# A change to a kernel

A Trainium2 kernel in raw Bass. Each change is traced through the code before it is run; then its result is given, and at the end why.

## The inputs

From the reference program:

~~~python
D_MODEL = 1024
BATCH = 1
SEQ = 2048
DEPTH = 1
DEC_BATCH = 1
DEC_SEQ = 64
PAST_LEN = 512
CHUNK = 64
Q_BLOCK = 128
MIX_WIDTH = D_MODEL
GLA_WIDTH = MIX_WIDTH // 2
GLA_HEADS = 4
GLA_DV = GLA_WIDTH // GLA_HEADS
GLA_DK = GLA_DV // 2
GLA_KEY = GLA_HEADS * GLA_DK
GATE_RANK = 16
GATE_NORM = 16.0
SB_WIDTH = MIX_WIDTH - GLA_WIDTH
SB_HEADS = 8
SB_HD = SB_WIDTH // SB_HEADS
D_FF = 4 * D_MODEL
EPS = 1e-6
SPLITS = (GLA_KEY, GLA_KEY, GLA_WIDTH, GLA_WIDTH, GATE_RANK, SB_WIDTH, SB_WIDTH, SB_WIDTH)
IN_COLS = sum(SPLITS)
SPLIT_IDX = [int(i) for i in np.cumsum(SPLITS)[:-1]]
kernel_name = 'gla_stickbreaking_hybrid_stream_step'
_drawn_inputs = setup_inputs
def setup_inputs(seed: int = 0) -> dict:
    key = jax.random.key(seed)
    ks = jax.random.split(key, 20)
    f32 = jnp.float32
    nrm = lambda k, s, sc: jax.random.normal(k, s, f32) * sc
    return {
        'x_prompt': nrm(ks[0], (BATCH, SEQ, D_MODEL), 1.0),
        'x_sample': nrm(ks[1], (DEC_BATCH, DEC_SEQ, D_MODEL), 1.0),
        'cache_sb_k': nrm(ks[2], (DEPTH, DEC_BATCH, PAST_LEN, SB_HEADS, SB_HD), 1.0),
        'cache_sb_v': nrm(ks[3], (DEPTH, DEC_BATCH, PAST_LEN, SB_HEADS, SB_HD), 1.0),
        'state_gla': nrm(ks[4], (DEPTH, DEC_BATCH, GLA_HEADS, GLA_DK, GLA_DV), 0.5),
        'norm1_g': 1.0 + nrm(ks[5], (DEPTH, D_MODEL), 0.02),
        'w_in': nrm(ks[6], (DEPTH, D_MODEL, IN_COLS), D_MODEL ** -0.5),
        'w_a2': nrm(ks[7], (DEPTH, GATE_RANK, GLA_KEY), GATE_RANK ** -0.5),
        'b_a2': nrm(ks[8], (DEPTH, GLA_KEY), 0.1),
        'q_norm_g': 1.0 + nrm(ks[9], (DEPTH, SB_HD), 0.02),
        'k_norm_g': 1.0 + nrm(ks[10], (DEPTH, SB_HD), 0.02),
        'gla_norm_g': 1.0 + nrm(ks[11], (DEPTH, GLA_DV), 0.02),
        'w_out': nrm(ks[12], (DEPTH, MIX_WIDTH, D_MODEL), MIX_WIDTH ** -0.5),
        'norm2_g': 1.0 + nrm(ks[13], (DEPTH, D_MODEL), 0.02),
        'w_up': nrm(ks[14], (DEPTH, D_MODEL, D_FF), D_MODEL ** -0.5),
        'w_down': nrm(ks[15], (DEPTH, D_FF, D_MODEL), D_FF ** -0.5),
    }
def setup_inputs(seed=0):
    import zlib
    import numpy as np
    out = dict(_drawn_inputs(seed))
    spreads = {}
    factors = {'q_norm_g': 52.858, 'gla_norm_g': 6.638, 'norm2_g': 3.265}
    for name, (base, spread) in spreads.items():
        noise = np.random.default_rng([zlib.crc32(name.encode()), seed]).standard_normal(out[name].shape)
        drawn = base * np.exp(spread * noise) if base else spread * noise
        out[name] = __import__('jax').numpy.asarray(drawn.astype(out[name].dtype))
    for name, factor in factors.items():
        out[name] = (out[name] * factor).astype(out[name].dtype)
    return out
~~~

## The kernel

This version passes the check below. Parts that the changes do not touch are left out, as marked.

~~~python
from collections import namedtuple
from contextlib import ExitStack
import concourse.bass as bass
from concourse import mybir
F32 = mybir.dt.float32
F32R = mybir.dt.float32r
ALU = mybir.AluOpType
ACT = mybir.ActivationFunctionType
AX = mybir.AxisListType
P = 128
D = 1024
KC = D // P
SEQ, DEC, PAST = 2048, 64, 512
TILES = SEQ // P + 1
ROWS = TILES * P
KEYS = SEQ + PAST + P
NEW_KEY_COL = SEQ + PAST
GLA_HEADS, DK, DV = 4, 64, 128
SB_HEADS, HD = 8, 64
RANK = 16
GATE_NORM = 16.0
D_FF = 4 * D
EPS = 1e-6
NEG = -(2.0 ** 100)
CHUNK = 64
LEVELS = (32, 16, 8, 4, 2, 1)
C_GQK, C_GV, C_GATE, C_ALR, C_SQ, C_SK, C_SV = 0, 512, 1024, 1536, 1552, 2064, 2576
G_QK, G_V, G_GATE, SB_Q, SB_K, SB_V = range(6)
GROUP_COLS = (C_GQK, C_GV, C_GATE, C_SQ, C_SK, C_SV)
NG = len(GROUP_COLS)
FULL_BLOCKS = 3
BT = 4
LAST_BT = TILES - FULL_BLOCKS * BT
NB = FULL_BLOCKS + 1
NTS = [BT] * FULL_BLOCKS + [LAST_BT]
ROWS_BEFORE = [sum(NTS[:b]) for b in range(NB + 1)]
NC = PAST // P
PAIRS = KC // 2
W_RING = 5
# ... lines 40 to 43 left out
DCOLS = (NL + 1) * P
SCOLS = NL * CHUNK + P
Use = namedtuple("Use", "at key by")
class Pool:
    def __init__(self, nc, tag):
        self.nc, self.tag, self.ctx, self.semaphores = nc, tag, ExitStack(), []
# ... lines 50 to 55 left out
            self.nc.all_engine_barrier()
        return done
    def sb(self, name, shape, dt=F32):
# ... lines 59 to 64 stand in the diff
    def sems(self, name, n):
        return [self.sem(f"{name}{i}") for i in range(n)]
    def block(self):
        return self.ctx.enter_context(self.nc.Block())
def raw(ap):
    return ap.bitcast(F32)
# ... lines 71 to 76 left out
class Streams:
    def __init__(self, *streams):
        self.streams = [[next(s), s] for s in streams]
    def to(self, pos):
# ... lines 81 to 89 left out
class Ring:
    def __init__(self, banks, uses):
        self.banks, self.uses = banks, sorted(uses)
        self.index = {u.key: k for k, u in enumerate(self.uses)}
        self.counts = {by: [sum(u.by == by for u in self.uses[:k + 1]) for k in range(len(self.uses))] for by in "AD"}
    def full(self, *key):
# ... lines 96 to 106 left out
class Front:
    def __init__(self):
        self.slots = [(b, g, j) for b in range(NB) for g in range(NG) for j in range(NTS[b])]
        self.number = {s: n for n, s in enumerate(self.slots)}
        self.end_all = len(self.slots) * SLOT
        self.items = [("c", t) for t in range(NC)] + [s for s in self.slots if s[1] in (SB_Q, SB_K)]
        self.item = {s: c for c, s in enumerate(self.items)}
        kept = [s for s in self.slots if s[1] not in (SB_Q, SB_K)]
        self.kept = {s: q for q, s in enumerate(kept)}
        by = {G_GATE: "D", SB_Q: "D", SB_K: "D", SB_V: "D"}
        self.pj = Ring(4, [Use(self.start(*s), s, by.get(s[1], "A")) for s in self.slots])
        tt = []
        for b in range(NB):
            for j in range(NTS[b]):
                if b == 0:
                    at = (-4.5e3, 3e3, 8.4e3, 13.8e3)[j]
                elif j < 3:
                    at = self.end(b - 1, SB_V, j + 1) + 20
                else:
                    at = self.end(b, 0, j - 3) + 20
                tt += [Use(at + a, ("x", b, j, a), "D") for a in range(2)]
                tt.append(Use(self.end(b, G_V, j) + 40, ("la", b, j, 0), "D"))
            for a in range(2):
                tt.append(Use(self.end(b, 0, 2 + a) + 60, ("alr", b, 0, a), "D"))
        for s in self.items:
            tt.append(Use(self.item_at(s) + 11000, ("t", self.item[s], 0, 0), "D"))
        self.tt = Ring(2, tt)
        self.p0, self.T = [], []
        first = [self.start(b, G_GATE, 1) for b in range(NB)] + [self.end_all]
        for b in range(NB):
            for j in range(NTS[b]):
                T = (first[b + 1] - first[b]) / NTS[b]
                self.p0.append(first[b] + j * T)
                self.T.append(T)
        order = (("pt", 0.0, "A"), ("pd00", 0.06, "A"), ("pd01", 0.06, "A"), ("pd10", 0.16, "A"), ("pd11", 0.16, "A"),
                 ("sc0", 0.38, "D"), ("sc1", 0.38, "D"), ("pu0", 0.50, "D"), ("pu1", 0.50, "D"),
                 ("sc2", 0.66, "D"), ("sc3", 0.66, "D"), ("po0", 0.92, "A"), ("po1", 0.92, "A"))
        self.gp = Ring(2, [Use(self.gla(t, x) + k, (name, t), by) for t in range(TILES) for k, (name, x, by) in enumerate(order)])
# ... lines 145 to 162 left out
def phase_front(nc, x, cache_k, cache_v, norm_g, w_in, w_a2, b_a2, qg, kg, ident, gla_g, state_in, sum_mats, end_mat, score_mask,
                qT, kT, vS, new_k, new_v, gqk, gv, sgate, la, mix, new_state):
    plan = Front()
    tiles = [(b, j) for b in range(NB) for j in range(NTS[b])]
    NW = NB * NG * PAIRS
    with Pool(nc, "fr") as m:
# ... lines 169 to 175 left out
        xh = m.sb("xh", [P, KC, LAST_BT * P], F32R)
        xl = m.sb("xl", [P, KC, LAST_BT * P], F32R)
# ... lines 178 to 221 left out
        tt = m.ps("tt", [P, 2, 512])
        gp = m.ps("gp", [P, 2, 512])
        s_c, s_cg, s_cl, s_cs = m.sem("consts"), m.sem("consts_gain"), m.sem("consts_gla"), m.sem("consts_set")
        s_x, s_sq, s_r1, s_rx, s_xn, s_xh = m.sems("x", 3), m.sem("sq"), m.sem("r1"), m.sem("rx"), m.sem("xn"), m.sem("xh")
# ... lines 226 to 228 left out
        s_tt, s_tta, s_ttd = m.sem("tt"), m.sem("tta"), m.sem("ttd")
# ... lines 230 to 258 left out
        def _(sp):
# ... lines 260 to 700 left out
        def _(dve):
# ... lines 702 to 730 left out
            def ranks():
                for b in range(NB):
                    half = NTS[b] * P // 2
# ... lines 734 to 831 left out
            def new_states():
                for t in range(TILES):
                    p = t % 2
                    for c in range(2):
# ... lines 836 to 844 left out
                        for a in range(2):
                            src = st[:, p, c, a]
# ... lines 847 to 853 left out
            def level_sums(pair, x):
                for t in range(TILES):
                    yield plan.gla(t, x)
                    for i in range(NL):
                        for e in range(2):
# ... lines 859 to 864 left out
                            part = sm[:, hd, i * CHUNK:(i + 1) * CHUNK].rearrange("p (n l) -> p n l", l=LEVELS[i])
# ... lines 866 to 876 left out
        def _(pool):
# ... lines 878 to 947 left out
MTS = [2, 4, 4, 4, 3]
MB = len(MTS)
MT = max(MTS)
W = MT * P
# ... lines 952 to 954 left out
FG = 256
FC = FG // P
NFG = D_FF // FG
OG = D // FG
UGENS, DGENS = OG // 2 + NFG, OG // 2 + NFG
BANKS = 4
MG = 3
UT = 4
# ... lines 963 to 972 left out
def attention_units(jobs):
    units = []
    for k, job in enumerate(jobs):
        for e, h in enumerate(job.heads):
            for i in range(0, 1 if job.sample else PROMPT[job.block], 2):
                pair = [(MTS[-1] - 1, job.keys)] if job.sample else [(i + d, FIRST[job.block] + i + d + 1) for d in range(2)]
                hi = pair[-1][1]
                while hi > 0:
                    lo = (hi - 1) // UT * UT
# ... lines 982 to 984 left out
                    hi = lo
# ... lines 986 to 989 left out
def value_loads(jobs, units):
    first, after = [], {}
# ... lines 992 to 1000 left out
        for e, lo, hi, at in parts:
# ... lines 1002 to 1008 left out
        for e, lo, hi, at in parts:
# ... lines 1010 to 1037 left out
        for part in range(1, len(up_banks(b, 0))):
# ... lines 1039 to 1048 left out
def on_u(kind, g, b=0):
    return (g + (b > 0)) % 2 == 1 if kind == "out" else g > 0 if kind == "up" else g == NFG - 1
def up_gen(kind, b, g):
    first = b * UGENS - (b > 0)
    if kind == "out":
        return first + g // 2
    if kind == "up":
        return first + OG // 2 + (b > 0) + g - 1
    return MB * UGENS - 1 if b == MB - 1 else (b + 1) * UGENS - 1 + OG // 2
def down_gen(kind, b, g):
    return b * DGENS + (g // 2 if kind == "out" else OG // 2 if kind == "up" else OG // 2 + 1 + g)
def up_cuts(b, g):
    n = TOKENS[b]
    if g == 0 and n > 2 * P:
        return [(0, 2 * P), (2 * P, n - 2 * P)]
    return [(0, n)] if n <= 512 else [(0, n // 2), (n // 2, n // 2)]
# ... lines 1065 to 1070 stand in the diff
    def __init__(self):
        self.use, self.start, self.end = {}, [], []
        self.u_end, self.d_end = [], []
        at = 0.0
        def bank(key, cost):
            self.use[key] = len(self.end)
            self.start.append(at)
            self.end.append(at + cost)
            return at + cost
        for kind, b, g, j in dense_order():
            if kind in ("mix", "hid"):
                for a in range(1 if kind == "mix" else 2):
                    at = bank((kind, b, j, a), 4 * T_TR)
            elif kind == "out":
                at = bank((kind, b, g, j), 3 * KC * T_256)
                if j == MTS[b] - 1:
                    (self.u_end if on_u(kind, g, b) else self.d_end).append(len(self.end))
            elif kind == "up" and g == 0:
                if j == 0 and b == 0:
                    at += CHAIN
                f, i = up_banks(b, g)[j]
                at = bank((kind, b, g, f, i), 3 * KC * (up_cuts(b, g)[i][1] / 2.4 + T_MM))
                if j == len(up_banks(b, g)) - 1:
                    self.d_end.append(len(self.end))
            elif kind == "up":
                for f in range(FC):
                    cost = 3 * KC * sum(n / 2.4 + T_MM for _, n in up_cuts(b, g))
                    for i, _ in enumerate(up_cuts(b, g)):
                        end = bank((kind, b, g, f, i), cost)
                    at = end
                self.u_end.append(len(self.end))
            else:
                for n in range(2):
                    at = bank((kind, b, g, j, n), 3 * FC * T_512)
                if j == MTS[b] - 1:
                    (self.u_end if on_u(kind, g, b) else self.d_end).append(len(self.end))
        self.total = at
        first = [self.start[self.use["mix", b, 0, 0]] for b in range(MB)]
        last = [self.end[self.use["mix", b, 1 if b else MTS[0] - 1, 0]] for b in range(MB)]
        self.region = [(-100e3, 0.0)] + [(last[b], first[b + 1]) for b in range(MB - 1)]
    def full(self, *key):
# ... lines 1112 to 1116 left out
def weave(plan, ranges, streams, parts):
    for b in range(MB):
        lo, hi = plan.region[b]
        first, n = ranges[b]
        slots = n + 5
        for i in range(slots):
            s = i - 1
            def unit(k):
                return first + s - k if 0 <= s - k < n else None
            for k, part in enumerate(parts):
# ... lines 1127 to 1134 stand in the diff
    ranges = []
    for b in range(MB):
        mine = [k for k, un in enumerate(units) if jobs[un.job].block == b]
        ranges.append((mine[0], len(mine)))
# ... lines 1139 to 1152 left out
    with Pool(nc, "st") as m:
# ... lines 1154 to 1168 left out
        ms = m.sb("ms", [P, KC // 2, W])
        mg = m.sb("mg", [P, MG, 512])
        xh = m.sb("xh", [P, KC, W], F32R)
        xl = m.sb("xl", [P, KC, W], F32R)
# ... lines 1173 to 1184 stand in the diff
        tp = m.ps("tp", [P, 512])
        po = m.ps("po", [P, 512])
        dp = m.ps("dp", [P, BANKS, 512])
        names = ("c", "cr", "cs", "z", "ab", "ex", "ln", "sp", "ss", "gt", "sc", "w", "tr", "wh", "wl", "pv", "oh", "of", "mh", "ml")
        (s_c, s_cr, s_cs, s_z, s_ab, s_ex, s_ln, s_sp, s_ss, s_gt, s_sc, s_w, s_tr, s_wh, s_wl, s_pv, s_oh, s_of, s_mh,
# ... lines 1190 to 1204 stand in the diff
            at = plan.done("out", b, OG - 1, j)
            if j >= 3:
                at = max(at, plan.done("hid", b, j - 3, 1))
            return min(at + after, plan.begun("hid", b, j, 0))
        def gen_start(end, i):
            return -60e3 if i == 0 else plan.end[end[i - 1] - 1]
        @block.sync
        def _(sp):
            sp.dma_start(idt[:], ident).then_inc(s_c, 16)
            sp.dma_start(dm, diag_mask).then_inc(s_c, 16)
            def load_kq(k):
# ... lines 1216 to 1221 left out
                def load(dst, src):
                    sp.dma_start(raw(dst).rearrange("p (e n) -> p e n", e=ne), src.rearrange("e p n -> p e n")).then_inc(s_kq[p], 16)
                load(kt[:, p, 0:ne * job.keys * P], kT[h0:h0 + ne, :, key0:key0 + job.keys * P])
                for half in range(2):
                    ps = slice(64 * half, 64 * half + 64)
                    load(qh[ps, p, 0:ne * nq], qT[h0:h0 + ne, 0:64, q0:q0 + nq])
                    load(ql[ps, p, 0:ne * nq], qT[h0:h0 + ne, 64:128, q0:q0 + nq])
            def load_v(k, e, lo, hi, at):
                job = jobs[k]
                key0 = SEQ if job.sample else 0
                slot = value_slot(jobs, k, e, lo)
# ... lines 1233 to 1268 stand in the diff
                        t = rows_before[b] + j
                        p = t % MG
                        if t < MG:
                            yield -70e3
                        else:
                            pb = max(i for i in range(MB) if rows_before[i] <= t - MG)
                            pj = t - MG - rows_before[pb]
                            yield plan.done("mix", pb, pj, 0)
                            sp.wait_ge(s_full, plan.full("mix", pb, pj, 0))
                        sp.dma_start(mg[:, p], rows(mix, t)).then_inc(s_mg[p], 16)
# ... lines 1279 to 1288 left out
            def row_stores():
                for b in range(MB):
                    for j in range(MTS[b]):
                        yield plan.done("down", b, NFG - 1, j, 1)
                        sp.wait_ge(s_fd, plan.full("down", b, NFG - 1, j, 1))
# ... lines 1294 to 1315 left out
        def _(pe):
# ... lines 1317 to 1343 left out
            def values(u):
                un = units[u]
                group = units[u - un.members + 1:u + 1]
                for at, count in sorted({value_need[un.job, un.e, un.lo + c] for c in range(un.n)}):
                    pe.wait_ge(s_v[at], count)
# ... lines 1349 to 1352 left out
                for k, (c, half) in enumerate(order):
                    cols = slice(sum(x.n <= c for x in group) * P, un.members * P)
                    slot = value_slot(jobs, un.job, un.e, un.lo + c)
# ... lines 1356 to 1358 left out
            def free(k):
                if k >= BANKS:
                    pe.wait_ge(s_fd, k - BANKS + 1)
            def mix_tile(b, j):
                t = rows_before[b] + j
                k = plan.use["mix", b, j, 0]
                yield plan.start[k]
                free(k)
                pe.wait_ge(s_mg[t % MG], 16 * (t // MG + 1))
# ... lines 1368 to 1373 stand in the diff
                free(k)
# ... lines 1375 to 1390 stand in the diff
                mm.then_inc(s_full, 1)
            def hid_tile(b, j):
                for a2 in range(2):
# ... lines 1394 to 1396 left out
                    if a2 == 0:
                        pe.wait_ge(s_hn, rows_before[b] + j + 1)
                    for c in range(4):
                        q = 4 * a2 + c
                        mm = pe.transpose(dp[:, k % BANKS, c * P:(c + 1) * P], hn[:, j % 3, q * P:(q + 1) * P], idt[:])
                    mm.then_inc(s_full, 1)
            def first_up_part(b, part):
                f, i = up_banks(b, 0)[part]
                at, size = up_cuts(b, 0)[i]
                k = plan.use["up", b, 0, f, i]
# ... lines 1407 to 1430 stand in the diff
                    n = 0
                    for q, (ww, xx) in enumerate(((hi, xh), (hi, xl), (lo, xh))):
# ... lines 1433 to 1438 stand in the diff
                                mm = pe.matmul(dp[:, k % BANKS, 0:size], ww[:, c, f * P:(f + 1) * P], xx[:, c, at:at + size],
                                               start=(q == 0 and c == 0), stop=(q == 2 and c == KC - 1))
                                if q == 2 and c == KC - 1:
                                    mm.then_inc(s_full, 1)
            def down_tile(b, gg, j):
                p = gg % 2
                for n in range(2):
# ... lines 1446 to 1464 stand in the diff
            def dense():
                for kind, b, gg, j in dense_order():
                    if kind == "mix":
                        yield from mix_tile(b, j)
                    elif kind == "out":
                        yield from out_tile(b, gg, j)
                    elif kind == "hid":
# ... lines 1472 to 1490 left out
        def _(act):
# ... lines 1492 to 1513 left out
            def transposed(u):
# ... lines 1515 to 1518 left out
                act.activation(wh[:, 0:un.n, un.side * P:(un.side + 1) * P],
                               tp[:, 0:un.n * P].rearrange("p (c k) -> p c k", k=P), ACT.Copy).then_inc(s_wh, 1)
            def output(u):
# ... lines 1522 to 1528 left out
                act.activation(ms[main:main + HD, un.h // 2, tile * P:(un.tile + 1) * P], po[other:other + HD, 0:un.members * P],
                               ACT.Copy).then_inc(s_oh, 1)
            def mixed_high():
                for b in range(MB):
                    for j in range(MTS[b]):
                        k = plan.use["mix", b, j, 0]
                        yield plan.end[k] + 1
                        act.wait_ge(s_full, k + 1)
                        if j == 0:
                            act.wait_ge(s_of, outs_done(b))
# ... lines 1539 to 1561 stand in the diff
                        for a2 in range(1 if kind == "mix" else 2):
                            k = plan.use[kind, b, j, a2]
                            yield plan.end[k]
                            act.wait_ge(s_full, k + 1)
                            act.activation(xh[:, 4 * a2:4 * a2 + 4, j * P:(j + 1) * P],
                                           dp[:, k % BANKS].rearrange("p (c k) -> p c k", k=P), ACT.Copy).then_inc(s_hi, 1)
            def squares():
                for b in range(MB):
                    for j in range(MTS[b]):
                        yield chain_start(b, j, 600.0)
                        act.wait_ge(s_fd, plan.full("out", b, OG - 1, j))
                        if j >= 3:
                            act.wait_ge(s_full, plan.full("hid", b, j - 3, 1))
                        elif b:
                            act.wait_ge(s_full, plan.full("hid", b - 1, MTS[b - 1] - 1, 1))
                        act.activation(hn[:, j % 3], ya[:, b % 2, j], ACT.Square, accum_out=ss[:, j % 3, 0:1]).then_inc(s_sq, 1)
            def hidden():
                for b in range(MB):
                    for gg in range(NFG):
                        for n, (f, i) in enumerate(up_banks(b, gg)):
# ... lines 1582 to 1585 left out
                            act.wait_ge(s_full, k + 1)
                            act.activation(u, u, ACT.Relu).then_inc(s_rl, 1)
# ... lines 1588 to 1608 left out
        def _(dve):
# ... lines 1610 to 1638 left out
            def transposed(u):
                un = units[u]
                dve.wait_ge(s_wh, u + 1)
                part = slice(un.side * P, (un.side + 1) * P)
                dve.tensor_tensor(wl[:, 0:un.n, part], tp[:, 0:un.n * P].rearrange("p (c k) -> p c k", k=P),
                                  raw(wh[:, 0:un.n, part]), ALU.subtract).then_inc(s_wl, 1)
            def output(u):
# ... lines 1646 to 1648 left out
                part = ms[main:main + HD, un.h // 2, tile * P:(un.tile + 1) * P]
# ... lines 1650 to 1670 left out
            def residuals():
                for b in range(MB):
                    for gg in range(OG):
                        for j in range(MTS[b]):
# ... lines 1675 to 1679 left out
                            part = ya[:, b % 2, j, gg * FG:(gg + 1) * FG]
# ... lines 1681 to 1703 left out
            def sums():
                for b in range(MB):
                    for gg in range(NFG):
                        for j in range(MTS[b]):
                            for n in range(2):
                                k = plan.use["down", b, gg, j, n]
                                yield plan.end[k]
                                dve.wait_ge(s_full, k + 1)
                                dve.wait_ge(s_fd, plan.full("down", b, gg - 1, j, n) if gg else plan.full("out", b, OG - 1, j))
                                part = ya[:, b % 2, j, n * 512:(n + 1) * 512]
                                dve.tensor_tensor(part, part, dp[:, k % BANKS], ALU.add).then_inc(s_fd, 1)
# ... lines 1715 to 1727 left out
        @block.gpsimd
        def _(pool):
# ... lines 1730 to 1746 stand in the diff
                        t = rows_before[b] + j
                        yield chain_start(b, j, 1700.0)
                        pool.wait_ge(s_cs, 3)
                        pool.wait_ge(s_sq, t + 1)
                        pool.tensor_scalar(ss[:, j % 3, 1:2], ss[:, j % 3, 0:1], 1.0 / D, EPS, ALU.mult, ALU.add).then_inc(s_msq, 1)
                        pool.wait_ge(s_msq, t + 1)
                        pool.tensor_tensor(ss[:, j % 3, 2:3], ss[:, j % 3, 1:2], half_pow[:], ALU.pow).then_inc(s_rs, 1)
# ... lines 1754 to 1758 left out
    for half in LEVELS:
# ... lines 1760 to 1769 left out
def layer(nc, x, ck, cv, state_in, norm1, w_in, w_a2, b_a2, qg, kg, gla_g, w_out, norm2, w_up, w_down,
          ident, diag_mask, sum_mats, end_mat, score_mask, y, new_k, new_v, new_state):
    def scratch(name, *shape):
        return nc.dram_tensor(name, shape, F32, kind="Internal").ap()
    qT = scratch("q_t", SB_HEADS, P, ROWS)
    kT = scratch("k_t", SB_HEADS, P, KEYS)
    vS = scratch("v_split", KEYS, SB_HEADS * 2 * HD)
# ... lines 1777 to 1785 stand in the diff
    from concourse import mybir as _mybir
    from concourse.bass_utils import run_bass_kernel_spmd as _run
    x = _np.concatenate([inputs["x_prompt"][0], inputs["x_sample"][0], _np.zeros((P - DEC, D), _np.float32)], 0)
    arrays = {"x": x, "cache_k": inputs["cache_sb_k"][0, 0], "cache_v": inputs["cache_sb_v"][0, 0].reshape(PAST, SB_HEADS * HD),
              "state_in": inputs["state_gla"][0, 0]}
    for name in ("norm1_g", "w_in", "w_a2", "b_a2", "q_norm_g", "k_norm_g", "gla_norm_g", "w_out", "norm2_g", "w_up", "w_down"):
# ... lines 1792 to 1800 left out
    args = [nc.dram_tensor(name, a.shape, _mybir.dt.from_np(a.dtype), kind="ExternalInput").ap() for name, a in arrays.items()]
    outs = {"y": (SEQ + DEC, D), "new_k": (SEQ + DEC, 512), "new_v": (SEQ + DEC, 512), "new_state": (2, GLA_HEADS, DK, DV)}
    for name, shape in outs.items():
        args.append(nc.dram_tensor(f"out_{name}", shape, F32, kind="ExternalOutput").ap())
# ... lines 1805 to 1811 left out
~~~

## The check

Each version is built for the chip and then run in the instruction-level simulator with its race detector on. The run must end, and the outputs must be finite and agree with the reference within bounds. A version can fail by a data race, a semaphore race, a deadlock, NaN or inf, wrong values, a read of memory that it has not written, or a refusal by the build. The simulator fills memory that was never written with NaN and refuses most reads of bytes that still belong to an earlier tile. The race detector takes semaphore waits and drains, with what follows from them, as order. Queue order serves between TensorE's matmuls and transposes, except in the row-tile case below; on another engine it does not order a compute instruction's write after an earlier compute instruction's read, whatever the distance. It also counts as data races, when nothing orders them, two engines on one PSUM bank and 32-partition quadrant, reads included; two matmuls from different row tiles of one tiling mode into one bank and quadrant; and two Pool instructions in which different Q7 cores both read or both write the same 16 partitions, the cores being counted from each operand's start partition. A wait on an engine's compute instruction covers its earlier compute instructions. Most reads of SBUF or PSUM bytes last written under another tensor's name are refused, padding included.

## Change 1, to the kernel above

~~~diff
--- before.py
+++ after.py
@@ -59,6 +59,10 @@
         return self.ctx.enter_context(self.nc.sbuf_tensor(f"{self.tag}_{name}", shape, dt))
     def ps(self, name, shape, dt=F32):
         return self.ctx.enter_context(self.nc.psum_tensor(f"{self.tag}_{name}", shape, dt))
+    def twice(self, name, shape):
+        with self.nc.sbuf_tensor(f"{self.tag}_{name}_raw", shape, F32) as plain:
+            pass
+        return plain, self.sb(name, shape, F32R)
     def sem(self, name):
         self.semaphores.append(self.nc.alloc_semaphore(f"{self.tag}_{name}"))
         return self.semaphores[-1]
@@ -1065,6 +1069,36 @@
 def up_banks(b, g):
     cuts = range(len(up_cuts(b, g)))
     return [(f, i) for i in cuts for f in range(FC)] if g == 0 else [(f, i) for f in range(FC) for i in cuts]
+def weight_gens(side):
+    gens = []
+    for b in range(MB + 1):
+        if side == "u":
+            gens += [] if b == MB else [("out", g) for g in range(OG) if on_u("out", g, b)]
+            gens += [("down", NFG - 1)] if b else []
+            gens += [] if b == MB else [("up", g) for g in range(1, NFG)]
+        elif b < MB:
+            gens += [("out", g) for g in range(OG) if not on_u("out", g, b)]
+            gens += [("up", 0)] + [("down", g) for g in range(NFG - 1)]
+    return gens
+class Weights:
+    def __init__(self, side, seen):
+        self.gens = weight_gens(side)
+        self.first, self.slot, self.count, self.over, self.splits = [], {}, {}, {}, [0]
+        held, loads = [], [0, 0, 0]
+        for i, gen in enumerate(self.gens):
+            first = gen not in seen and (gen[0] != "out" or on_u("out", gen[1]) == (side == "u"))
+            if first:
+                seen[gen] = side, i
+            self.first.append(first)
+            self.splits.append(self.splits[-1] + first)
+            for part in ("raw", "hi", "lo") if first else ("hi", "lo"):
+                n = len(held)
+                self.slot[i, part] = n % 3
+                self.over[i, part] = held[n - 3] if n >= 3 else None
+                held.append((i, part))
+                if part == "raw" or not first:
+                    loads[n % 3] += 1
+                    self.count[i, part] = 16 * loads[n % 3]
 CHAIN = 3000.0
 T_MM, T_256, T_512, T_TR = 13.0, 120.0, 227.0, 110.0
 class Plan:
@@ -1127,8 +1161,10 @@
                 part(unit)
                 streams.to(lo + (hi - lo) * (i + (k + 1) / len(parts)) / slots - 1.0)
     streams.to(plan.total + 1e9)
-def phase_stream(nc, qT, kT, vS, ident, diag_mask, mix, x, w_out, norm_g, w_up, w_down, y):
+def phase_stream(nc, qT, kT, vS, ident, diag_mask, mix, x, w_out, norm_g, w_up, w_down, w_split, y):
     plan = Plan()
+    first_use = {}
+    wts_u, wts_d = Weights("u", first_use), Weights("d", first_use)
     jobs = attention_jobs()
     units = attention_units(jobs)
     NU = len(units)
@@ -1173,12 +1209,8 @@
         ya = m.sb("ya", [P, 2, MT, D])
         hn = m.sb("hn", [P, 3, D])
         ss = m.sb("ss", [P, 3, 3])
-        ur = m.sb("ur", [P, KC, FG])
-        uh = m.sb("uh", [P, KC, FG], F32R)
-        ul = m.sb("ul", [P, KC, FG], F32R)
-        dr = m.sb("dr", [P, FC, D])
-        dh = m.sb("dh", [P, FC, D], F32R)
-        dl = m.sb("dl", [P, FC, D], F32R)
+        ru, wu = m.twice("wu", [P, 3, KC * FG])
+        rd, wd = m.twice("wd", [P, 3, KC * FG])
         th = m.sb("th", [P, 2, FC, W], F32R)
         tl = m.sb("tl", [P, 2, FC, W], F32R)
         z = m.ps("z", [P, 2, 512])
@@ -1190,15 +1222,16 @@
          s_ml) = [m.sem(n) for n in names]
         s_gb = m.sem("gb")
         s_kq, s_v = m.sems("kq", 2), m.sems("v", NK // UT)
-        names = ("full", "fd", "hi", "ur", "uh", "ul", "dr", "dh", "dl", "rl", "th", "sr", "sq", "msq", "rs", "hn")
-        (s_full, s_fd, s_hi, s_ur, s_uh, s_ul, s_dr, s_dh, s_dl, s_rl, s_th, s_sr, s_sq, s_msq, s_rs, s_hn) = [m.sem(n) for n in names]
+        names = ("full", "fd", "hi", "uh", "ul", "us", "dh", "dl", "ds", "rl", "th", "sr", "sq", "msq", "rs", "hn")
+        (s_full, s_fd, s_hi, s_uh, s_ul, s_us, s_dh, s_dl, s_ds, s_rl, s_th, s_sr, s_sq, s_msq, s_rs, s_hn) = [m.sem(n) for n in names]
+        s_u, s_d = m.sems("u", 3), m.sems("d", 3)
         s_mg, s_x, s_yo = m.sems("mg", MG), m.sems("x", MT), m.sems("yo", MT)
         block = m.block()
         rows_before = [sum(MTS[:b]) for b in range(MB + 1)]
         cuts_before = [[sum(FC * len(up_cuts(i, q)) for i in range(b) for q in range(NFG)) +
                         sum(FC * len(up_cuts(b, q)) for q in range(g)) for g in range(NFG)] for b in range(MB)]
-        uh2, ul2, ur2 = [t[:].rearrange("p c n -> p (c n)").rearrange("p (f n) -> p f n", n=D) for t in (uh, ul, ur)]
-        dr8, dh8, dl8 = [t[:].rearrange("p f n -> p (f n)").rearrange("p (c n) -> p c n", n=FG) for t in (dr, dh, dl)]
+        by_k, by_f = [[[t[:, q].rearrange("p (c n) -> p c n", n=n) for q in range(3)] for t in (wu, wd)] for n in (FG, D)]
+        raw_k, raw_f = [[[t[:, q].rearrange("p (c n) -> p c n", n=n) for q in range(3)] for t in (ru, rd)] for n in (FG, D)]
         def outs_done(b):
             return outs[ranges[b][0] + ranges[b][1]]
         def chain_start(b, j, after):
@@ -1233,36 +1266,80 @@
                 cols = slice(job.heads[e] * 2 * HD, (job.heads[e] + 1) * 2 * HD)
                 sp.dma_start(raw(v[:, slot:slot + hi - lo]), vS[key0 + lo * P:key0 + hi * P, cols]
                              .rearrange("(t p) c -> p t c", p=P)).then_inc(s_v[at], 16)
+            def piece(gen, half):
+                kind, g = gen
+                return w_split[{"out": 0, "up": OG, "down": OG + NFG}[kind] + g, :, half]
+            def plain(gen):
+                kind, g = gen
+                if kind == "down":
+                    return w_down[g * FG:(g + 1) * FG, :].rearrange("(f p) n -> p f n", p=P)
+                return (w_out if kind == "out" else w_up)[:, g * FG:(g + 1) * FG].rearrange("(c p) n -> p c n", p=P)
+            def stored(gen):
+                side, i = first_use[gen]
+                if side == "u":
+                    sp.wait_ge(s_us, 32 * wts_u.splits[i + 1])
+                else:
+                    sp.wait_ge(s_ds, 32 * wts_d.splits[i + 1])
             def up_loads():
-                i = 0
-                for b in range(MB + 1):
-                    groups = [] if b == MB else [("out", g) for g in range(OG) if on_u("out", g, b)]
-                    groups += [("down", NFG - 1)] if b else []
-                    groups += [] if b == MB else [("up", g) for g in range(1, NFG)]
-                    for kind, g in groups:
-                        yield -80e3 if i == 0 else gen_start(plan.u_end, i - 1)
-                        if i:
-                            sp.wait_ge(s_ul, 2 * i)
-                        if kind == "down":
-                            sp.dma_start(ur2, w_down[g * FG:, :].rearrange("(c p) n -> p c n", p=P)).then_inc(s_ur, 16)
+                def vacated(i, part):
+                    if wts_u.over[i, part]:
+                        q, what = wts_u.over[i, part]
+                        if what == "raw":
+                            sp.wait_ge(s_ul, 2 * wts_u.splits[q + 1])
                         else:
-                            src = (w_out if kind == "out" else w_up)[:, g * FG:(g + 1) * FG]
-                            sp.dma_start(ur[:], src.rearrange("(c p) n -> p c n", p=P)).then_inc(s_ur, 16)
-                        i += 1
+                            sp.wait_ge(s_full, plan.u_end[q])
+                            if wts_u.first[q]:
+                                sp.wait_ge(s_us, 32 * wts_u.splits[q + 1])
+                for i, gen in enumerate(wts_u.gens):
+                    yield -80e3 if i == 0 else gen_start(plan.u_end, i - 1)
+                    if wts_u.first[i]:
+                        vacated(i, "raw")
+                        at = wts_u.slot[i, "raw"]
+                        sp.dma_start((raw_f if gen[0] == "down" else raw_k)[0][at], plain(gen)).then_inc(s_u[at], 16)
+                    else:
+                        stored(gen)
+                        vacated(i, "hi")
+                        at = wts_u.slot[i, "hi"]
+                        sp.dma_start(raw(wu[:, at]), piece(gen, 0)).then_inc(s_u[at], 16)
+                    if i and wts_u.first[i - 1]:
+                        sp.wait_ge(s_ul, 2 * wts_u.splits[i])
+                        for half, part in enumerate(("hi", "lo")):
+                            sp.dma_start(piece(wts_u.gens[i - 1], half), raw(wu[:, wts_u.slot[i - 1, part]])).then_inc(s_us, 16)
+                    if not wts_u.first[i]:
+                        yield gen_start(plan.u_end, i)
+                        vacated(i, "lo")
+                        at = wts_u.slot[i, "lo"]
+                        sp.dma_start(raw(wu[:, at]), piece(gen, 1)).then_inc(s_u[at], 16)
             def down_loads():
-                for b in range(MB):
-                    for k in range(DGENS):
-                        i = b * DGENS + k
-                        yield -80e3 if i == 0 else gen_start(plan.d_end, i - 1)
-                        if i:
-                            sp.wait_ge(s_dl, 2 * i)
-                        if k <= OG // 2:
-                            g = 2 * k + (b > 0)
-                            src = w_out[:, g * FG:(g + 1) * FG] if k < OG // 2 else w_up[:, 0:FG]
-                            sp.dma_start(dr8, src.rearrange("(c p) n -> p c n", p=P)).then_inc(s_dr, 16)
+                def vacated(i, part):
+                    if wts_d.over[i, part]:
+                        q, what = wts_d.over[i, part]
+                        if what == "raw":
+                            sp.wait_ge(s_dl, 2 * wts_d.splits[q + 1])
                         else:
-                            f = k - OG // 2 - 1
-                            sp.dma_start(dr[:], w_down[f * FG:(f + 1) * FG, :].rearrange("(c p) n -> p c n", p=P)).then_inc(s_dr, 16)
+                            sp.wait_ge(s_full, plan.d_end[q])
+                            if wts_d.first[q]:
+                                sp.wait_ge(s_ds, 32 * wts_d.splits[q + 1])
+                for i, gen in enumerate(wts_d.gens):
+                    yield -80e3 if i == 0 else gen_start(plan.d_end, i - 1)
+                    if wts_d.first[i]:
+                        vacated(i, "raw")
+                        at = wts_d.slot[i, "raw"]
+                        sp.dma_start((raw_f if gen[0] == "down" else raw_k)[1][at], plain(gen)).then_inc(s_d[at], 16)
+                    else:
+                        stored(gen)
+                        vacated(i, "hi")
+                        at = wts_d.slot[i, "hi"]
+                        sp.dma_start(raw(wd[:, at]), piece(gen, 0)).then_inc(s_d[at], 16)
+                    if i and wts_d.first[i - 1]:
+                        sp.wait_ge(s_dl, 2 * wts_d.splits[i])
+                        for half, part in enumerate(("hi", "lo")):
+                            sp.dma_start(piece(wts_d.gens[i - 1], half), raw(wd[:, wts_d.slot[i - 1, part]])).then_inc(s_ds, 16)
+                    if not wts_d.first[i]:
+                        yield gen_start(plan.d_end, i)
+                        vacated(i, "lo")
+                        at = wts_d.slot[i, "lo"]
+                        sp.dma_start(raw(wd[:, at]), piece(gen, 1)).then_inc(s_d[at], 16)
             def mix_loads():
                 for b in range(MB):
                     for j in range(MTS[b]):
@@ -1368,6 +1445,27 @@
                 for c in range(4):
                     mm = pe.transpose(dp[:, k % BANKS, c * P:(c + 1) * P], mg[:, t % MG, c * P:(c + 1) * P], idt[:])
                 mm.then_inc(s_full, 1)
+            def high_ready(side, i):
+                if side == "u" and wts_u.first[i]:
+                    pe.wait_ge(s_uh, 2 * wts_u.splits[i + 1])
+                elif side == "u":
+                    pe.wait_ge(s_u[wts_u.slot[i, "hi"]], wts_u.count[i, "hi"])
+                elif wts_d.first[i]:
+                    pe.wait_ge(s_dh, 2 * wts_d.splits[i + 1])
+                else:
+                    pe.wait_ge(s_d[wts_d.slot[i, "hi"]], wts_d.count[i, "hi"])
+            def low_ready(side, i):
+                if side == "u" and wts_u.first[i]:
+                    pe.wait_ge(s_ul, 2 * wts_u.splits[i + 1])
+                elif side == "u":
+                    pe.wait_ge(s_u[wts_u.slot[i, "lo"]], wts_u.count[i, "lo"])
+                elif wts_d.first[i]:
+                    pe.wait_ge(s_dl, 2 * wts_d.splits[i + 1])
+                else:
+                    pe.wait_ge(s_d[wts_d.slot[i, "lo"]], wts_d.count[i, "lo"])
+            def halves(side, i, views):
+                w = wts_u if side == "u" else wts_d
+                return [views[side == "d"][w.slot[i, part]] for part in ("hi", "lo")]
             def out_tile(b, gg, j):
                 k = plan.use["out", b, gg, j]
                 yield plan.start[k]
@@ -1375,16 +1473,17 @@
                 if gg == 0:
                     pe.wait_ge(s_fd, plan.full("mix", b, j, 0))
                     pe.wait_ge(s_ml, rows_before[b] + j + 1)
-                if j == 0 and on_u("out", gg, b):
-                    pe.wait_ge(s_ul, 2 * (up_gen("out", b, gg) + 1))
-                elif j == 0:
-                    pe.wait_ge(s_dl, 2 * (down_gen("out", b, gg) + 1))
-                hi, lo = (uh, ul) if on_u("out", gg, b) else (dh8, dl8)
+                side, i = ("u", up_gen("out", b, gg)) if on_u("out", gg, b) else ("d", down_gen("out", b, gg))
+                if j == 0:
+                    high_ready(side, i)
+                hi, lo = halves(side, i, by_k)
                 n = 0
-                for q, (xx, ww) in enumerate(((xh, hi), (xh, lo), (xl, hi))):
+                for q, (xx, ww) in enumerate(((xh, hi), (xl, hi), (xh, lo))):
                     for c in range(KC):
                         if n:
                             yield plan.start[k] + n * T_256
+                        if j == 0 and q == 2 and c == 0:
+                            low_ready(side, i)
                         mm = pe.matmul(dp[:, k % BANKS, 0:FG], xx[:, c, j * P:(j + 1) * P], ww[:, c, :],
                                        start=(q == 0 and c == 0), stop=(q == 2 and c == KC - 1))
                         n += 1
@@ -1407,24 +1506,29 @@
                 cost = (plan.end[k] - plan.start[k]) / (3 * KC)
                 yield plan.start[k]
                 free(k)
+                gen = down_gen("up", b, 0)
                 if part == 0:
-                    pe.wait_ge(s_dl, 2 * (down_gen("up", b, 0) + 1))
+                    high_ready("d", gen)
                 if f == 0:
                     pe.wait_ge(s_fd, plan.full("hid", b, MTS[b] - 1 if i else 1, 1))
+                hi, lo = halves("d", gen, by_k)
                 n = 0
-                for q, (ww, xx) in enumerate(((dh8, xh), (dh8, xl), (dl8, xh))):
+                for q, (ww, xx) in enumerate(((hi, xh), (hi, xl), (lo, xh))):
                     for c in range(KC):
                         if n:
                             yield plan.start[k] + n * cost
                         n += 1
+                        if part == 0 and q == 2 and c == 0:
+                            low_ready("d", gen)
                         mm = pe.matmul(dp[:, k % BANKS, 0:size], ww[:, c, f * P:(f + 1) * P], xx[:, c, at:at + size],
                                        start=(q == 0 and c == 0), stop=(q == 2 and c == KC - 1))
                 mm.then_inc(s_full, 1)
             def up_tile(b, gg):
                 cuts = up_cuts(b, gg)
                 yield plan.begun("up", b, gg, 0, 0)
-                pe.wait_ge(s_ul, 2 * (up_gen("up", b, gg) + 1))
-                hi, lo = uh, ul
+                gen = up_gen("up", b, gg)
+                high_ready("u", gen)
+                hi, lo = halves("u", gen, by_k)
                 for f in range(FC):
                     ks = [plan.use["up", b, gg, f, i] for i in range(len(cuts))]
                     cost = (plan.end[ks[0]] - plan.start[ks[0]]) / (3 * KC)
@@ -1433,6 +1537,8 @@
                         for c in range(KC):
                             yield plan.start[ks[0]] + n * cost
                             n += 1
+                            if f == 0 and q == 2 and c == 0:
+                                low_ready("u", gen)
                             for k, (at, size) in zip(ks, cuts):
                                 if q == 0 and c == 0:
                                     free(k)
@@ -1446,19 +1552,19 @@
                     k = plan.use["down", b, gg, j, n]
                     yield plan.start[k]
                     free(k)
+                    side, i = ("u", up_gen("down", b, gg)) if on_u("down", gg) else ("d", down_gen("down", b, gg))
                     if j == 0 and n == 0:
-                        if on_u("down", gg):
-                            pe.wait_ge(s_ul, 2 * (up_gen("down", b, gg) + 1))
-                        else:
-                            pe.wait_ge(s_dl, 2 * (down_gen("down", b, gg) + 1))
+                        high_ready(side, i)
                         pe.wait_ge(s_fd, plan.full("up", b, gg, FC - 1, len(up_cuts(b, gg)) - 1))
-                    hi, lo = (uh2, ul2) if on_u("down", gg) else (dh, dl)
+                    hi, lo = halves(side, i, by_f)
                     at = 0
-                    for q, (tt, ww) in enumerate(((th, hi), (th, lo), (tl, hi))):
+                    for q, (tt, ww) in enumerate(((th, hi), (tl, hi), (th, lo))):
                         for f in range(FC):
                             if at:
                                 yield plan.start[k] + at * T_512
                             at += 1
+                            if j == 0 and n == 0 and q == 2 and f == 0:
+                                low_ready(side, i)
                             mm = pe.matmul(dp[:, k % BANKS, :], tt[:, p, f, j * P:(j + 1) * P], ww[:, f, n * 512:(n + 1) * 512],
                                            start=(q == 0 and f == 0), stop=(q == 2 and f == FC - 1))
                     mm.then_inc(s_full, 1)
@@ -1539,23 +1645,34 @@
                         act.activation(xh[:, KC // 2:KC, j * P:(j + 1) * P], ms[:, :, j * P:(j + 1) * P], ACT.Copy).then_inc(s_mh, 1)
             def up_splits():
                 for i in range(MB * UGENS):
+                    if not wts_u.first[i]:
+                        continue
                     yield gen_start(plan.u_end, i)
-                    act.wait_ge(s_ur, 16 * (i + 1))
+                    at, to = wts_u.slot[i, "raw"], wts_u.slot[i, "hi"]
+                    act.wait_ge(s_u[at], wts_u.count[i, "raw"])
                     if i:
                         act.wait_ge(s_full, plan.u_end[i - 1])
-                        act.wait_ge(s_ul, 2 * i)
+                        act.wait_ge(s_ul, 2 * wts_u.splits[i])
+                        if wts_u.first[i - 1]:
+                            act.wait_ge(s_us, 32 * wts_u.splits[i])
                     for k in range(2):
-                        c = slice(4 * k, 4 * k + 4)
-                        act.activation(uh[:, c], ur[:, c], ACT.Copy).then_inc(s_uh, 1)
+                        c = slice(1024 * k, 1024 * k + 1024)
+                        act.activation(wu[:, to, c], ru[:, at, c], ACT.Copy).then_inc(s_uh, 1)
             def down_splits():
                 for i in range(MB * DGENS):
+                    if not wts_d.first[i]:
+                        continue
                     yield gen_start(plan.d_end, i)
-                    act.wait_ge(s_dr, 16 * (i + 1))
+                    at, to = wts_d.slot[i, "raw"], wts_d.slot[i, "hi"]
+                    act.wait_ge(s_d[at], wts_d.count[i, "raw"])
                     if i:
                         act.wait_ge(s_full, plan.d_end[i - 1])
-                        act.wait_ge(s_dl, 2 * i)
+                        act.wait_ge(s_dl, 2 * wts_d.splits[i])
+                        if wts_d.first[i - 1]:
+                            act.wait_ge(s_ds, 32 * wts_d.splits[i])
                     for k in range(2):
-                        act.activation(dh[:, k], dr[:, k], ACT.Copy).then_inc(s_dh, 1)
+                        c = slice(1024 * k, 1024 * k + 1024)
+                        act.activation(wd[:, to, c], rd[:, at, c], ACT.Copy).then_inc(s_dh, 1)
             def high_halves():
                 for kind, b, _, j in dense_order():
                     if kind in ("mix", "hid"):
@@ -1730,17 +1847,24 @@
             pool.memset(half_pow[:], -0.5).then_inc(s_cs, 1)
             def up_rests():
                 for i in range(MB * UGENS):
+                    if not wts_u.first[i]:
+                        continue
+                    at, hi, lo = [wts_u.slot[i, part] for part in ("raw", "hi", "lo")]
                     for k in range(2):
                         yield gen_start(plan.u_end, i)
-                        c = slice(4 * k, 4 * k + 4)
-                        pool.wait_ge(s_uh, 2 * i + k + 1)
-                        pool.tensor_tensor(ul[:, c], ur[:, c], raw(uh[:, c]), ALU.subtract).then_inc(s_ul, 1)
+                        c = slice(1024 * k, 1024 * k + 1024)
+                        pool.wait_ge(s_uh, 2 * wts_u.splits[i] + k + 1)
+                        pool.tensor_tensor(wu[:, lo, c], ru[:, at, c], raw(wu[:, hi, c]), ALU.subtract).then_inc(s_ul, 1)
             def down_rests():
                 for i in range(MB * DGENS):
+                    if not wts_d.first[i]:
+                        continue
+                    at, hi, lo = [wts_d.slot[i, part] for part in ("raw", "hi", "lo")]
                     for k in range(2):
                         yield gen_start(plan.d_end, i)
-                        pool.wait_ge(s_dh, 2 * i + k + 1)
-                        pool.tensor_tensor(dl[:, k], dr[:, k], raw(dh[:, k]), ALU.subtract).then_inc(s_dl, 1)
+                        c = slice(1024 * k, 1024 * k + 1024)
+                        pool.wait_ge(s_dh, 2 * wts_d.splits[i] + k + 1)
+                        pool.tensor_tensor(wd[:, lo, c], rd[:, at, c], raw(wd[:, hi, c]), ALU.subtract).then_inc(s_dl, 1)
             def scales():
                 for b in range(MB):
                     for j in range(MTS[b]):
@@ -1777,9 +1901,10 @@
     gqk, gv = scratch("gla_qk", ROWS, 512), scratch("gla_v", ROWS, 512)
     sgate, la = scratch("gate", ROWS, 512), scratch("log_a", ROWS, 256)
     mix = scratch("mix", ROWS, 512)
+    w_split = scratch("w_split", OG + 2 * NFG, P, 2, KC * FG)
     phase_front(nc, x, ck, cv, norm1, w_in, w_a2, b_a2, qg, kg, ident, gla_g, state_in, sum_mats, end_mat, score_mask,
                 qT, kT, vS, new_k, new_v, gqk, gv, sgate, la, mix, new_state)
-    phase_stream(nc, qT, kT, vS, ident, diag_mask, mix, x, w_out, norm2, w_up, w_down, y)
+    phase_stream(nc, qT, kT, vS, ident, diag_mask, mix, x, w_out, norm2, w_up, w_down, w_split, y)
 def kernel(**inputs):
     import numpy as _np
     import concourse.bacc as _bacc
~~~

### Trace

1. The hunks, in order.
 - `twice`: two SBUF tensors, F32 `plain` (released at once) and F32R (kept).
 - `weight_gens`, `Weights`: generation lists, three slots per side, `first`, `over`, `count`, `splits`.
 - `phase_stream`: new DRAM argument `w_split`; `wu`/`ru` and `wd`/`rd` replace `ur,uh,ul,dr,dh,dl`.
 - Semaphores: `s_ur`, `s_dr` go; `s_us`, `s_ds`, `s_u[3]`, `s_d[3]` come. Views `by_k`, `by_f`, `raw_k`, `raw_f`.
 - SP: raw loads, split stores, reloads of hi and lo.
 - PE: `high_ready`, `low_ready`, `halves`; term order in out and down tiles.
 - ACT and Pool: splits only for `first` generations, on slot views.
 - `layer`: scratch `w_split`.

2. Shapes and space. `KC * FG` = 8·256 = 2048 and `FC * D` = 2·1024 = 2048, so both views fit a slot of 8 KiB per partition. Old buffers: 6·8 = 48 KiB. New: 2·24 = 48 KiB, since `plain` is released before its twin is allocated with equal shape and element size. `w_split` has 4+32 = 36 entries and the largest index is 4+16+15 = 35. Space and indices agree.

3. Do the generation numbers agree with `up_gen` and `down_gen`? UGENS = DGENS = 18. Side u, b=0: out 1, out 3, up 1..15, which is 17 (0..16). b=1: out 0 at 17, out 2 at 18, down 15 at 19, up 1 at 20. `up_gen("out",1,0)` = 18-1 = 17; `up_gen("down",0,15)` = 18-1+2 = 19; `up_gen("up",1,1)` = 17+2+1 = 20. The last is 89 = 5·18-1. Side d, b=0: out 0, out 2, up 0, down 0..14, again 18. They agree.

4. Which are first uses? For u: 0..16 and 19. Out 0 and out 2 at 17 and 18 fail the `on_u("out", gen[1]) == (side == "u")` test, so they are reloaded from what d splits as its generations 0 and 1. For d: 0..17; out 1 and out 3 at 18 and 19 come from u. Each `w_split` entry thus has exactly one storing side, and `first_use` names it.

5. Slots while all are first. Generation i takes raw, hi, lo at n = 3i, 3i+1, 3i+2, hence slots 0, 1, 2. Raw i overwrites raw i-1: SP waits `s_ul, 2 * wts_u.splits[q + 1]`, which follows Pool's second read, itself behind ACT's second read through `s_uh`. ACT writes hi i over hi i-1 after `s_full, plan.u_end[i - 1]` (PE), `s_ul` (Pool) and `s_us, 32 * splits[i]` (store DMA). Pool writes lo i only after `s_uh` of i, and therefore after ACT's same waits. No write is left unordered here.

6. The transition on u. Entry 51 is hi 17 in slot 0, over raw 16: `s_ul` 34. Entry 52 is lo 17 in slot 1, over hi 16: `s_full` u_end[16] and `s_us` 32·17. Entry 53, hi 18, slot 2, is over lo 16: the same waits. Entry 54, lo 18, slot 0, is over hi 17: u_end[17]. Entry 55, raw 19, slot 1, is over lo 17: u_end[17]. Hi 19, slot 2, is over hi 18: ACT waits u_end[18]. Lo 19, slot 0, is over lo 18: through `s_uh`. Hi 20, slot 1, is over raw 19: `s_ul` 36. Lo 20, slot 2, is over hi 19: u_end[19] and `s_us` 32·18. From there hi i sits over lo i-2 and lo i over hi i-1, each behind the `s_full` of its reader.

7. Could ACT's missing `s_us` wait at 19 (`first[18]` is False) let two generations' stores share the semaphore in flight? Generation 16's stores were issued in SP's iteration 17, and lo 17 in that iteration waits `s_us` 544 before SP goes on. Generation 19's stores come in iteration 20. Elsewhere ACT's split i waits for the stores of i-1, and the stores of i wait for that split. The DMA page of the Trainium skill warns that two DMAs in flight on one semaphore can satisfy a partial count; here only the full 32 per generation is waited for, with nothing later in flight at ACT's waits and at lo 17's.

8. The per-slot load semaphores. A second load into a slot follows a reader that waited on the first: ACT for raw, PE for hi and lo. `high_ready` and `low_ready` run in the first tile of each generation (`j == 0`, `part == 0`, `f == 0`, `n == 0`), before the first read of each half. `count` adds 16 per raw or reload on the same slot in SP's order. The increments match.

9. DRAM order. A reload reads `w_split` only after `stored(gen)` on the storing side's full count, and the store waits for `s_ul` or `s_dl` of both halves. Could SP wait for a store that it issues later itself? Out 0 at u 17 needs `s_ds` 32, issued in d iteration 1 near -60e3. Down 14 (d 17) is stored in d iteration 18 and reloaded at 35. Down 15 (u 19) is stored at u 20 and reloaded a block later. None is self-blocking.

10. Deadlock through blocked queues. The old SP waited `s_ul` 2·i at `gen_start(i-1)`, and the store now waits the same event at the same time. Lo i waits u_end[i-1] after `yield gen_start(plan.u_end, i)`, the planned time of that end; a later SP item is planned no earlier, and a d generation beginning after that time also follows u_end[i-1] on PE. ACT's split i needs the stores of i-1, issued at `gen_start(i-1)`, one generation sooner. No cycle appears.

11. Names and dtypes. Raw slots are written and read as `ru`/`rd`; hi and lo are written as `wu`/`wd`, by ACT, Pool or DMA over a whole slot, and read under that name, `raw(...)` being a bitcast of it. Every slot is refilled whole on change of name. SP's DMAs move F32 to F32, so there is no cast, which the DMA page gives to GpSimd alone. Pool touches SBUF only. Reloaded halves are the same bits that were split.

12. Values. Out and down now add hi·hi, lo-of-activation·hi, then hi·lo-of-weight; `start` stays on q=0 and `stop` on q=2, so the group per bank is unchanged. The PSUM page's first-matmul rule still holds with a wait in the middle of the group.

13. Weighing. The riskiest new access is the reload of lo 17 into slot 1, still read by PE and by the store DMA; `s_full` u_end[16] with `s_us` 544 closes it. The aliased `plain` tensor rests on the allocator giving both names one address. No fault was found, so the forecast is a pass.

Verdict before the run: it passes the check (chance of passing: 80 in 100).

### Result

The version passed the check. It also gave the right result on a Trainium2 chip.

## Why change 1 passed

A near version deadlocked:

~~~text
DeadlockException: Deadlock detected!
simulate(): machine quiescent with 12 timeline(s) still parked — deadlock:
  Core 0: SP waits for an instruction of its own.
  Core 0: SP is stuck at I-10391 (DMACopy, kernel.py:1333): st_us (Sem132) is 0 and must be >= 576. SP I-10410 (DMACopy, kernel.py:1307) would add 16, but comes 14 instructions after this wait, on the same engine; 39 more instructions would add to it.
  Core 0: PL is stuck at I-38908 (TensorTensor, kernel.py:1857): st_uh (Sem130) is 2 and must be >= 3. ACT I-27217 (Activation, kernel.py:1660) would add 1, but comes 57 instructions after I-27118, where ACT is stuck; 37 more instructions would add to it.
[cut]
~~~

From that version to this one:

~~~diff
--- before.py
+++ after.py
@@ -1087,5 +1087,5 @@
         held, loads = [], [0, 0, 0]
         for i, gen in enumerate(self.gens):
-            first = gen not in seen
+            first = gen not in seen and (gen[0] != "out" or on_u("out", gen[1]) == (side == "u"))
             if first:
                 seen[gen] = side, i
~~~

The easiest break is an SP cycle: SP issues every split's stores and also waits for them before the reloads. `Weights("u", first_use)` is built before `Weights("d", first_use)` and claims every unseen generation. In the u list ("out", 0) and ("out", 2) first come in block 1, as generations 17 and 18, while the d list uses them in block 0 as generations 0 and 1.

The condition `(gen[0] != "out" or on_u("out", gen[1]) == (side == "u"))` keeps u from claiming these two. They stay first uses on d, so d loads them plain and splits them.

The near version has only `gen not in seen`. There u claims out 0 as its 18th split, so `stored` on d's generation 0 waits for 32·18 = 576 on `s_us`. The message shows this: `st_us` is 0 and must be >= 576, while SP I-10410, which would add 16, stands 14 instructions later on the same engine. The message does not name the generation, but 576 matches u generation 17. The Pool wait on `st_uh` depends on a stuck ACT and is likely a consequence.

The deciding rule, from the message and the code, is that an engine cannot pass a wait whose increments it issues later itself. Here the reloads at u 17 and 18 wait for `s_ds` 32 and 64, stored much earlier.

The trace in hindsight. Step 9 decided it, asking "Could SP wait for a store that it issues later itself?", on top of step 4, which quoted the extra condition and found that out 0 and out 2 fail it on u. Recounting the generation numbers, slots 51 to 59, the 544 and 32·18 waits and `w_split`'s 36 entries gives the same values. Step 13 left open whether both names of the twin tensors get one address; the passing run and the right result on the chip show only that the addresses given do no harm in this build. Steps 8 to 10 lean on the order made by `dense_order` and `Streams.to`, whose bodies are left out; step 10's plan-time argument was done by hand, and the run found no cycle.

To carry over. When several instruction streams share one issuing queue and one stream reloads what another stored, check for every shared item that the side recorded as its first user really comes first in the schedule, not merely first in the order in which the plans are built.
